# A change to a kernel

A Trainium2 kernel in raw Bass. Each change is traced through the code before it is run; then its result is given, and at the end why.

## The inputs

From the reference program:

~~~python
D_MODEL = 1024
BATCH = 1
SEQ = 1024
DEPTH = 1
DEC_BATCH = 8
DEC_SEQ = 8
PAST_LEN = 1024
PAGE_SIZE = 128
HEAD_DIM = 64
N_ATT_HEADS = 8
ATT_WIDTH = N_ATT_HEADS * HEAD_DIM
N_ML_HEADS = 8
ML_WIDTH = N_ML_HEADS * HEAD_DIM
DIL_GROUPS = ((128, 1), (512, 4), (2048, 16))
W_MAX = max(w for w, _ in DIL_GROUPS)
ML_CHUNK = 64
CONV_W = 4
N_MEM = 256
N_X_HEADS = 4
X_HEAD_DIM = D_MODEL // N_X_HEADS
D_FF = -(-8 * D_MODEL // (3 * 256)) * 256
RMS_EPS = 1e-6
NEG_INIT = -1e30
PROJ_SPLITS = (ATT_WIDTH, ATT_WIDTH, ATT_WIDTH, 2 * ML_WIDTH, ML_WIDTH, ML_WIDTH, N_ML_HEADS, N_ML_HEADS)
N_IN = sum(PROJ_SPLITS)
kernel_name = 'hybrid_dilated_attn_mlstm_decoder_step'
~~~

The reference program's inputs, by name, type and shape:

~~~text
x_prompt: float32 [1, 1024, 1024]
x_sample: float32 [8, 8, 1024]
mem_prompt: float32 [1, 256, 1024]
cache_win_k: float32 [8, 1024, 8, 64]
cache_win_v: float32 [8, 1024, 8, 64]
cache_mem_k: float32 [8, 256, 4, 256]
cache_mem_v: float32 [8, 256, 4, 256]
state_conv: float32 [8, 3, 1024]
state_mlstm_C: float32 [8, 8, 64, 64]
state_mlstm_n: float32 [8, 8, 64]
state_mlstm_m: float32 [8, 8]
g_mix: float32 [1024]
w_in: float32 [1024, 3600]
conv_w: float32 [4, 1024]
conv_b: float32 [1024]
b_ig: float32 [8]
b_fg: float32 [8]
b_og: float32 [512]
g_attn_out: float32 [512]
g_mlstm_out: float32 [512]
w_out: float32 [1024, 1024]
g_cross: float32 [1024]
g_mem: float32 [1024]
w_cq: float32 [1024, 1024]
w_ck: float32 [1024, 1024]
w_cv: float32 [1024, 1024]
w_co: float32 [1024, 1024]
g_ffn: float32 [1024]
w_gate: float32 [1024, 2816]
w_up: float32 [1024, 2816]
w_down: float32 [2816, 1024]
g_final: float32 [1024]
~~~

## The kernel

This version passes the check below. Parts that the changes do not touch are left out, as marked.

~~~python
from contextlib import ExitStack
import numpy as np
import concourse.bass as bass
from concourse import mybir
F32 = mybir.dt.float32
F32R = mybir.dt.float32r
ALU = mybir.AluOpType
ACT = mybir.ActivationFunctionType
AX_X = mybir.AxisListType.X
P = 128
D = 1024
KB = D // P
SEQ = 1024
DB, DT = 8, 8
NS = DB * DT
N = SEQ + NS
TT = 9
PAST = 1024
H, HD = 8, 64
NP = H // 2
AW = H * HD
NMEM, XH, XD = 256, 4, 256
# ... lines 23 to 28 left out
NC = SEQ // P
G_MIX, G_CROSS, G_MEM, G_FFN, G_FINAL = 0, 8, 16, 24, 32
G_ATT, G_ML, CONV_W, CONV_B, B_OG, N_PAR = 40, 44, 48, 80, 88, 92
def constants():
# ... lines 33 to 42 left out
    rows = lambda x: np.broadcast_to(x.reshape(NP, 1, 2, DT, -1), (NP, 2, 2, DT, x.shape[-1])).reshape(P, -1)
# ... lines 44 to 70 left out
def build(nc, A, O):
    with ExitStack() as ctx:
        def sem(name):
            return ctx.enter_context(nc.semaphore(name))
        PS = ctx.enter_context(nc.psum_tensor("psum", [P, 8, 512], F32))
        BASE = 16512
        AT = {"ident": 0, "ones": 128, "params_T": 256, "eps": 352, "small": 360, "sample_q_wide": 512,
              "sample_k_new": 2560, "sample_v_new": 2816, "scratch": 3328, "weights": 7680, "x_hi": 13824, "x_lo": 22528,
              "wide": 31232, "end": 52992}
        def sb(name, *shape, at=None, dt=F32):
            at = AT[name] if at is None else at
            return nc.alloc_sbuf_tensor_at(name, list(shape), dt, offset=BASE + 4 * at)
        HB = sb("wide", P, AT["end"] - AT["wide"])
        XT0 = sb("residual_T_first", P, KB * N, at=AT["wide"])
        BIG = KB * N
        XTF = sb("residual_T", P, KB * N, at=AT["wide"] + BIG + 4352)
        XHI, XLO = (sb(n, P, KB * N, dt=F32R) for n in ("x_hi", "x_lo"))
        XN = sb("work_1", P, KB * N, at=AT["x_hi"])
        XW = sb("work_2", P, KB * N, at=AT["x_lo"])
        WRT = sb("weights_work", P, 6144, at=AT["weights"])
# ... lines 91 to 95 left out
        SC = sb("scratch", P, 4352)
# ... lines 97 to 103 left out
        SMALL = sb("small", P, 96)
        XT_DRAM = nc.dram_tensor("residual_T_dram", [P, KB * N], F32, kind="Internal").ap()
        def cut(t, start, *shape):
            n = int(np.prod(shape))
            v = t[:, start:start + n]
            if len(shape) == 2:
                return v.rearrange("p (a b) -> p a b", b=shape[1])
            if len(shape) == 3:
                return v.rearrange("p (a b c) -> p a b c", b=shape[1], c=shape[2])
            return v
# ... lines 114 to 137 left out
        def stored(ins):
            ins.then_inc(out_stored, 16)
            stores[0] += 1
# ... lines 141 to 153 left out
        def proj_load(sp, views, blocks, n0, nk=KB, start=0):
# ... lines 155 to 169 left out
        def take(dve, dst, j, b, nr, scale, chunks):
            dve.wait_ge(z_ready, b + 1)
            for c, (t0, w) in enumerate(chunks):
                out, src, r = dst[:, j, t0:t0 + w], PS[:, 3 * (b % 2) + c, 0:w], nr[:, t0:t0 + w]
# ... lines 174 to 195 left out
        def products(s, x, nk, chunks, before=lambda k: None, slot=None, k0=0):
# ... lines 197 to 217 left out
        def square(act, src, k, cols, j0):
            if j0 + k >= 2:
                act.wait_ge(sq_summed, j0 + k - 1)
            nc.scalar.activation(nsq[:, (j0 + k) % 2, 0:cols], src[:, k, 0:cols], ACT.Square).then_inc(sq_ready, 1)
        def add_square(dve, acc, k, cols, j0):
            dve.wait_ge(sq_ready, j0 + k + 1)
            if k:
                dve.wait_ge(sq_summed, j0 + k)
                nc.vector.tensor_tensor(acc[:, 0:cols], acc[:, 0:cols], nsq[:, (j0 + k) % 2, 0:cols], ALU.add).then_inc(sq_summed, 1)
            else:
                nc.vector.tensor_copy(acc[:, 0:cols], nsq[:, (j0 + k) % 2, 0:cols]).then_inc(sq_summed, 1)
        def high(src, hi, k, cols, gain):
            nc.scalar.activation(hi[:, k, 0:cols], src[:, k, 0:cols], ACT.Copy, scale=PAR[:, gain + k:gain + k + 1]).then_inc(n_high, 1)
        def low(dve, src, hi, lo, k, cols, gain, s0):
            dve.wait_ge(n_high, s0 + k + 1)
            nc.vector.scalar_tensor_tensor(out=lo[:, k, 0:cols], in0=src[:, k, 0:cols], scalar=PAR[:, gain + k:gain + k + 1],
                                           in1=hi[:, k, 0:cols].bitcast(F32), op0=ALU.mult, op1=ALU.subtract).then_inc(n_low, 1)
# ... lines 235 to 252 left out
        def sums_hooks(pe, acc, summed, sums, n, first, tail, s0=None):
# ... lines 254 to 265 left out
        def load_inputs(sp):
            sp.dma_start(IDENT[:, :], A["ident"]).then_inc(x_landed[0], 16)
# ... lines 268 to 270 left out
            sp.dma_start(xs[0:NS, TT - 1, :], A["x_sample"].rearrange("b t d -> (b t) d")).then_inc(x_landed[2], 16)
            row = lambda a: a.rearrange("(k p) -> k p", p=P)
            for a, r, n in (("g_mix", G_MIX, 8), ("g_cross", G_CROSS, 8), ("g_mem", G_MEM, 8), ("g_ffn", G_FFN, 8),
                            ("g_final", G_FINAL, 8), ("g_attn_out", G_ATT, 4), ("g_mlstm_out", G_ML, 4),
                            ("conv_b", CONV_B, 8), ("b_og", B_OG, 4)):
                sp.dma_start(par_rows[r:r + n, :], row(A[a])).then_inc(par_landed, 16)
            sp.dma_start(par_rows[CONV_W:CONV_W + 32, :], A["conv_w"].rearrange("j (k p) -> (j k) p", p=P)).then_inc(par_landed, 16)
# ... lines 278 to 302 left out
        def cache_copy(eng, b, which):
            o, a = (("win_k_s", "cache_win_k"), ("win_v_s", "cache_win_v"))[which]
            eng.dma_start(O[o][b, 0:PAST].rearrange("(p r) h d -> p (r h d)", p=P),
                          A[a][b].rearrange("(p r) h d -> p (r h d)", p=P)).then_inc(cache_stored, 16)
# ... lines 307 to 340 left out
        def kv_store(sp):
            bias_load(sp, 0)
            wk, wv = (O[n][0].rearrange("(t p) h d -> p t (h d)", p=P) for n in ("win_k_p", "win_v_p"))
            for t in range(TT):
                sp.wait_ge(kv_taken, 2 * t + 1)
                if t < TT - 1:
                    sp.dma_start(wk[:, t, :], k_stage[:, t % 4, :]).then_inc(k_stored[t % 4], 16)
                    sp.wait_ge(kv_taken, 2 * t + 2)
                    stored(sp.dma_start(wv[:, t, :], vtok[:, t, :]))
                else:
                    sp.wait_ge(kv_taken, 2 * t + 2)
                    for b in range(DB):
                        rows = slice(b * DT, (b + 1) * DT)
                        sp.dma_start(O["win_k_s"][b, PAST:PAST + DT].rearrange("t h d -> t (h d)"),
                                     k_stage[rows, t % 4, :]).then_inc(k_stored[t % 4], 16)
                        stored(sp.dma_start(O["win_v_s"][b, PAST:PAST + DT].rearrange("t h d -> t (h d)"), VNEW[rows, :]))
# ... lines 357 to 359 left out
        def q_wide_pool(pool):
            chains["pool"](nc.gpsimd.memset(QX[:, :, :, :], 0.0))
            for e in range(2):
                rows = slice(HD * e, HD * e + HD)
                for odd in range(2):
                    c0 = 16 * odd + DT * e
                    chains["pool"](nc.gpsimd.tensor_copy(QX[rows, :, odd::2, c0:c0 + DT],
                                                         aq[rows, :, SEQ:N].rearrange("p j (b t) -> p j b t", t=DT)[:, :, odd::2]))
# ... lines 368 to 378 left out
        def bias_load(sp, p):
            sp.dma_start(bias_tab[p % 2], A["prompt_bias"][2 * p:2 * p + 2].rearrange("h p n -> p h n")).then_inc(tab_landed[p % 2], 16)
# ... lines 381 to 388 left out
        def att_tensor(pe):
            def scores(u):
# ... lines 391 to 393 left out
                for g, n in key_groups(u):
                    for e in range(2):
                        rows = slice(HD * e, HD * e + HD)
                        mm = nc.tensor.matmul(PS[:, 2 * e + g, 0:n * P], aq[rows, p, qb * P:(qb + 1) * P],
                                              ak[rows, p, 512 * g:512 * g + n * P], start=True, stop=True, tile_position=(HD * e, 0))
# ... lines 399 to 410 left out
            def values(u):
# ... lines 412 to 415 left out
                for j in range(qb + 1):
                    for e in range(2):
                        mm = nc.tensor.matmul(PS[HD * e:HD * e + HD, 6 + u % 2, 0:P], vtok[:, j, (2 * p + e) * HD:(2 * p + e + 1) * HD],
                                              prob_T[:, u % 2, e, j * P:(j + 1) * P], start=(j == 0), stop=(j == qb),
                                              tile_position=(0, HD * e))
# ... lines 421 to 428 left out
        amax, asum, arec, negm = (SMALL[:, 8 * i:8 * i + 8] for i in range(4))
        def att_vector(dve):
            def logits(u):
# ... lines 432 to 438 left out
                for e in range(2):
                    i = 2 * (u % 4) + e
                    nc.vector.tensor_tensor_reduce(
                        logit[u % 3][e][:, 0:w], PS[:, 2 * e:2 * e + 2, :].rearrange("p a b -> p (a b)")[:, 0:w],
                        bias_tab[p % 2][:, e, SEQ - w:SEQ], -1.0, -3 * NEG, ALU.add, ALU.min, negm[:, i:i + 1]).then_inc(logit_ready, 1)
            def scale(u, e):
# ... lines 445 to 448 left out
                nc.vector.tensor_scalar(x, x, arec[:, i:i + 1], None, ALU.mult).then_inc(prob_scaled, 1)
# ... lines 450 to 488 left out
        att_sums = sb("att_sums", P, N, at=AT["sample_q_wide"] + NP * DB * 32)
# ... lines 490 to 492 left out
        def att_squares_pool(pool):
# ... lines 494 to 496 left out
            chain(nc.gpsimd.tensor_tensor(acc, cat[:, 0, 0:SEQ], cat[:, 0, 0:SEQ], ALU.mult))
            for k in range(1, NP):
                chain(nc.gpsimd.tensor_tensor(att_square, cat[:, k, 0:SEQ], cat[:, k, 0:SEQ], ALU.mult))
                last = nc.gpsimd.tensor_tensor(acc, acc, att_square, ALU.add)
# ... lines 501 to 506 left out
        V1W = HD + 1
        WIDE = 96
        VPAD = 32
        v1 = cut(XN, VPAD, TT, H * V1W)
        v1_flat = cut(XN, 0, VPAD + TT * H * V1W)
        ML0 = VPAD + TT * H * V1W
# ... lines 513 to 518 left out
        colx = cut(XN, ML0 + 3112, TT, 3, H)
        dec = cut(XN, ML0 + 3328, NP, NC + DB)
        gate_small = sb("gate_small", P, 56, at=AT["small"] + 96)
# ... lines 522 to 524 left out
        gate_w = cut(WRT, 5120, KB, P)
# ... lines 526 to 530 left out
        conv_tail = SMALL[:, 72:96].rearrange("p (k j) -> p k j", k=KB)
# ... lines 532 to 534 left out
        tail_stage = cut(WRT, 4 * N, D)
        gw_landed, gate_ready, ml_landed = sem("gw_landed"), sem("gate_ready"), sem("ml_landed")
        def ml_loads(sp):
            sp.wait_ge(gw_zeroed, 1)
            wv = w_view(A["w_in"])
# ... lines 540 to 543 left out
        def ml_early_loads(sp):
            sp.wait_ge(out_stored, 16 * mark["kv"])
            sp.wait_ge(o_ready, len(UNITS))
            with nc.allow_non_contiguous_dma(reason="small tables and columns"):
                for dst, src in ((restart[0:H], A["restart"]),
                                 (bgate[0:H, 0:1], A["b_ig"].rearrange("(a b) -> a b", b=1)),
                                 (bgate[32:32 + H, 0:1], A["b_fg"].rearrange("(a b) -> a b", b=1)),
                                 (mrow[0:H, NC:NC + DB], A["state_mlstm_m"].rearrange("b h -> h b")),
                                 (state_rows[0:DB * 3], A["state_conv"].rearrange("b j c -> (b j) c"))):
                    sp.dma_start(dst, src).then_inc(ml_early, 16)
        def ml_tables(sp):
            sp.wait_ge(phase_done, 4 * PH["ml_proj"])
            with nc.allow_non_contiguous_dma(reason="small tables"):
                for dst, src in ((head_sel[0:H].rearrange("p a b -> p (a b)"), A["head_sel"]),
                                 (pair_sel[0:H].rearrange("p a b -> p (a b)"), A["pair_sel"]),
                                 (causal, A["causal"]), (sample_causal[0:NS], A["sample_causal"]),
                                 (batch_sel[0:NS], A["batch_sel"])):
                    sp.dma_start(dst, src).then_inc(ml_landed, 16)
# ... lines 562 to 569 left out
        def gates_vector(dve):
            dve.wait_ge(gate_ready, 1)
            for c, (t0, w) in enumerate(CHUNKS):
                for r in (slice(0, H), slice(32, 32 + H)):
                    last = nc.vector.tensor_tensor(g_raw[r, t0:t0 + w], PS[r, c, 0:w], nr[r, t0:t0 + w], ALU.mult)
# ... lines 575 to 600 left out
        def v1_pool(pool):
            chains["pool"](nc.gpsimd.memset(v1_flat[:, 0:VPAD], 0.0))
            nc.gpsimd.memset(v1[:, :, :].rearrange("p t (h d) -> p (t h) d", h=H)[:, :, HD:V1W], 1.0)
            nc.gpsimd.memset(cst[:, :, :], 0.0)
        def conv_store(sp):
            sp.wait_ge(ct_taken, 3)
            for b in range(DB):
                r = b * DT + DT - 3
                stored(sp.dma_start(O["conv_s"][b], mrows_stage[r:r + 3, :]))
            mark["conv_rows"] = stores[0]
        def conv_tail_store(sp):
            sp.wait_ge(ct_taken, 3 + TT + 2)
            stored(sp.dma_start(O["conv_p"][0], tail_stage[0:3, :]))
# ... lines 614 to 619 left out
        def conv_block(dve, k):
# ... lines 621 to 625 left out
            chain(nc.vector.tensor_scalar(acc[:, 0:SEQ], qk[:, k, 0:SEQ], conv_weight(3, k), conv_bias(k), ALU.mult, ALU.add))
            for j in (2, 1, 0):
                s = 3 - j
                last = nc.vector.scalar_tensor_tensor(out=acc[:, s:SEQ], in0=qk[:, k, 0:SEQ - s], scalar=conv_weight(j, k),
                                                      in1=acc[:, s:SEQ], op0=ALU.mult, op1=ALU.add)
# ... lines 631 to 637 left out
        def conv_vector(dve):
            dve.wait_ge(pool_made, CONV_X)
            dve.wait_ge(ct_taken, 1)
            for j in (3, 2, 1, 0):
                for k in range(2 * NP):
                    x = conv_x[:, k, :, j:j + DT]
                    if j == 3:
                        last = nc.vector.tensor_scalar(conv_s[:, k], x, conv_weight(j, k), conv_bias(k), ALU.mult, ALU.add)
                    else:
                        last = nc.vector.scalar_tensor_tensor(out=conv_s[:, k], in0=x, scalar=conv_weight(j, k), in1=conv_s[:, k],
                                                              op0=ALU.mult, op1=ALU.add)
# ... lines 649 to 665 left out
        def gate_bias_vector(dve):
            dve.wait_ge(ml_early, 16 * 5)
            dve.wait_ge(gates_read, 1)
            nc.vector.tensor_scalar(gi[0:H], g_raw[0:H], bgate[0:H, 0:1], None, ALU.add)
            nc.vector.tensor_scalar(gf[0:H], g_raw[32:32 + H], bgate[32:32 + H, 0:1], None, ALU.add).then_inc(gate_rows, 1)
# ... lines 671 to 673 left out
        def gate_sums_vector(dve):
# ... lines 675 to 678 left out
            nc.vector.tensor_tensor_scan(gb[0:H], restart[0:H], gf[0:H], 0.0, ALU.mult, ALU.add)
        def gate_maxima_vector(dve):
            nc.vector.tensor_tensor_scan(gm[0:H, 0:SEQ], gf[0:H, 0:SEQ], gi[0:H, 0:SEQ], NEG, ALU.add, ALU.max)
            for b in range(DB):
                t = slice(SEQ + b * DT, SEQ + (b + 1) * DT)
                last = nc.vector.tensor_tensor_scan(gm[0:H, t], gf[0:H, t], gi[0:H, t], mrow[0:H, NC + b:NC + b + 1],
                                                    ALU.add, ALU.max)
# ... lines 686 to 695 left out
        def gate_rows_vector(dve):
            nc.vector.tensor_copy(rows4[64:64 + H, :], gw[0:H])
            nc.vector.tensor_tensor(chunk3(rows4[96:96 + H]), chunk3(gw[0:H]),
                                    chunk3(rows4[0:H])[:, :, P - 1:P].to_broadcast([H, NC, P]), ALU.add)
            nc.vector.tensor_tensor(batch3(rows4[96:96 + H]), batch3(gw[0:H]),
                                    batch3(rows4[0:H])[:, :, DT - 1:DT].to_broadcast([H, DB, DT]), ALU.add)
            nc.vector.tensor_tensor(dkrow[0:H, 0:NC], rows4[0:H, P - 1:SEQ:P], mrow[0:H, 0:NC], ALU.add)
            nc.vector.tensor_tensor(dkrow[0:H, NC:], rows4[0:H, SEQ + DT - 1:N:DT], mrow[0:H, NC:], ALU.add).then_inc(gate_rows, 1)
        def gate_keep_vector(dve):
# ... lines 705 to 708 left out
            nc.vector.tensor_tensor(chunk3(g8), chunk3(g8), m8[:, 0:NC].unsqueeze(2).to_broadcast([H, NC, P]), ALU.add)
            chain(nc.vector.tensor_tensor(batch3(g8), batch3(g8), m8[:, NC:].unsqueeze(2).to_broadcast([H, DB, DT]), ALU.add))
# ... lines 711 to 752 left out
        def mix_turn_scalar(act):
            chain = chains["act"]
            def take(g):
                n = P if g != TT - 1 else NS
                act.wait_ge(ct_turned, 3 + g + 1)
                nc.scalar.activation(v1[0:n, g, :].rearrange("p (h d) -> p h d", h=H)[:, :, 0:HD],
# ... lines 759 to 762 left out
            nc.scalar.activation(colx[:, :, 0, :], cols[:, :, 0, :], ACT.Exp)
            nc.scalar.activation(colx[:, :, 1, :], cols[:, :, 1, :], ACT.Exp, scale=-1.0)
            chain(nc.scalar.activation(colx[:, :, 2, :], cols[:, :, 3, :], ACT.Exp))
            nc.scalar.activation(colx[:, :, 2, :], colx[:, :, 2, :], ACT.Copy, scale=HD ** -0.5)
            act.wait_ge(dec_ready, 1)
            nc.scalar.activation(dec[:, :, :], PS[:, 7, 0:64].rearrange("p (a b) -> p a b", a=NP), ACT.Exp)
# ... lines 769 to 782 left out
                                      PS[0:n, 4 + b, 0:nt * P].rearrange("p (t a x) -> p t a x", t=nt, a=4)[:, :, :, 0:H])\
                    .then_inc(cols_taken, 1)
            for g in range(1, TT):
                take(g)
        def m_store(sp):
            sp.wait_ge(gate_rows, ROWS_MADE)
            with nc.allow_non_contiguous_dma(reason="one value per head"):
                stored(sp.dma_start(O["m_p"].rearrange("a h -> h a"), m_out[0:H, 0:1]))
                stored(sp.dma_start(O["m_s"].rearrange("b h -> h b"), m_out[0:H, 1:1 + DB]))
        lb = cut(SC, 0, H, P)
        la2 = cut(SC, 1024, H, P), cut(SC, 2048, H, P)
        mnum = cut(SC, 3072, H, V1W)
        hout = cut(SC, 3592, H, HD)
        kw = cut(XW, TT * AW + N, AW)
# ... lines 797 to 803 stand in the diff
        n_stage = cut(HB, BIG + 2 * NP * N + 4096, 40)
        n_out = cut(HB, BIG + 2 * NP * N + 4096 + 40, P)
        c_inter, c_inter_read = sem("chunk_inter"), sem("chunk_inter_read")
        c_ready, c_l, c_e, c_a, c_num, c_h, c_ht, c_cat, c_kw, c_upd, c_state = (
            sem(n) for n in ("chunk_scores", "chunk_logits", "chunk_weights", "chunk_a", "chunk_num", "chunk_h",
                             "chunk_h_turned", "chunk_done", "chunk_kw", "chunk_update", "chunk_state"))
        def place(h):
            return 4 * (h % 2) + h // 2
        def scores_tensor(pe, c, n):
            t0 = c * P
            for p in range(NP):
                for e in range(2):
                    rows = slice(HD * e, HD * e + HD)
                    nc.tensor.matmul(PS[0:n, e, p * P:p * P + n], qk[rows, NP + p, t0:t0 + n], qk[rows, p, t0:t0 + n],
                                     start=True, stop=True, tile_position=(HD * e, 0))
# ... lines 819 to 823 left out
        def num_tensor(pe, c, n):
            pe.wait_ge(c_a, c + 1)
            for h in reversed(range(H)):
                b0, v0 = (h % 4) * V1W, c * H * V1W + h * V1W
                mm = nc.tensor.matmul(PS[0:n, 4 + h // 4, b0:b0 + WIDE], la2[c % 2][0:n, place(h), 0:n],
                                      v1_flat[0:n, VPAD + V1W - WIDE + v0:][:, 0:WIDE], start=True, stop=True)
# ... lines 830 to 836 left out
        def chunk_tensor(pe):
            scores_tensor(pe, 0, P)
            for c in range(NC):
                if c:
                    pe.wait_ge(c_state, c)
                for p in range(NP):
                    mm = nc.tensor.matmul(PS[:, 6 + p // 2, (p % 2) * 2 * V1W:(p % 2 + 1) * 2 * V1W], qk[:, p, c * P:(c + 1) * P],
# ... lines 844 to 848 left out
                if c:
                    pe.wait_ge(c_cat, c)
# ... lines 851 to 853 left out
                for p in range(NP):
                    mm = nc.tensor.matmul(PS[:, 6 + p // 2, (p % 2) * 2 * V1W:(p % 2 + 1) * 2 * V1W], kw[:, p * P:(p + 1) * P],
                                          v1[:, c, p * 2 * V1W:(p + 1) * 2 * V1W], start=True, stop=True)
# ... lines 857 to 868 left out
        def chunk_pool(pool, chunks):
            for c in chunks:
                n = P if c < NC else NS
                if 0 < c < NC:
                    pool.wait_ge(c_upd, c)
                nc.gpsimd.tensor_tensor(kw[0:n, :].rearrange("p (h d) -> p h d", h=H),
                                        ktok[0:n, c, :].rearrange("p (h d) -> p h d", h=H),
                                        colx[0:n, c, 2, :].unsqueeze(2).to_broadcast([n, H, HD]), ALU.mult).then_inc(c_kw, 1)
        def chunk_logits(dve, c, n, mask):
            dve.wait_ge(c_ready, c + 1)
            if c and c < NC:
                dve.wait_ge(c_a, c)
            nc.vector.tensor_tensor(lb[0:n, :, 0:n], bank2(n, 2), mask.unsqueeze(1).to_broadcast([n, H, n]), ALU.add).then_inc(c_l, 1)
        def bank2(n, b, banks=2):
            return PS[0:n, b:b + banks, :].rearrange("p a (h t) -> p (a h) t", h=4)[:, :, 0:n]
        def chunk_weights(dve, c, n):
            dve.wait_ge(c_e, c + 1)
            nc.vector.scalar_tensor_tensor(out=la2[c % 2][0:n, :, 0:n], in0=bank2(n, 0), scalar=HD ** -0.5, in1=lb[0:n, :, 0:n],
                                           op0=ALU.mult, op1=ALU.mult).then_inc(c_a, 1)
        def chunk_inter(dve, c, n):
            iw = colx[0:n, c, 0, :].rearrange("p (a h) -> p a h", a=2)
            m4 = mnum[0:n].rearrange("p (a h) d -> p a h d", a=2)
            for a in range(2):
                ins = nc.vector.tensor_tensor(m4[:, a], PS[0:n, 6 + a, 0:4 * V1W].rearrange("p (h d) -> p h d", h=4),
                                              iw[:, a].unsqueeze(2).to_broadcast([n, 4, V1W]), ALU.mult)
            chains["dve"](ins)
        def chunk_output(dve, c, n):
            chain = chains["dve"]
            m4 = mnum[0:n].rearrange("p (a h) d -> p a h d", a=2)
            dve.wait_ge(c_num, c + 1)
            for a in range(2):
                last = nc.vector.tensor_tensor(m4[:, a], PS[0:n, 4 + a, WIDE - V1W:WIDE + 3 * V1W].rearrange("p (h d) -> p h d", h=4),
                                               m4[:, a], ALU.add)
            chain(last)
            chain(nc.vector.tensor_scalar(den[0:n], mnum[0:n, :, HD], -1.0, None, ALU.mult))
            chain(nc.vector.tensor_tensor(den[0:n], den[0:n], mnum[0:n, :, HD], ALU.max))
            chain(nc.vector.tensor_tensor(den[0:n], den[0:n], colx[0:n, c, 1, :], ALU.max))
            chain(nc.vector.reciprocal(rden[0:n], den[0:n]))
            nc.vector.tensor_tensor(hout[0:n], mnum[0:n, :, 0:HD], rden[0:n].unsqueeze(2).to_broadcast([n, H, HD]), ALU.mult)\
                .then_inc(c_h, 1)
        def chunk_place(dve, c, n, t0):
            dve.wait_ge(c_ht, c + 1)
            nc.vector.tensor_tensor(sig_o[:, :, t0:t0 + n], PS[:, 4, :].rearrange("p (j t) -> p j t", j=NP)[:, :, 0:n],
                                    sig_o[:, :, t0:t0 + n], ALU.mult).then_inc(c_cat, 1)
        def state_decay(state, c):
            for e in range(2):
                rows, cs = slice(HD * e, HD * e + HD), slice(V1W * e, V1W * e + V1W)
                last = nc.vector.tensor_tensor(state[rows, :, cs], state[rows, :, cs],
                                               dec[rows, :, c:c + 1].to_broadcast([HD, NP, V1W]), ALU.mult)
            chains["dve"](last)
        def state_add(state, banks, signal):
            for e in range(2):
                rows, cs = slice(HD * e, HD * e + HD), slice(V1W * e, V1W * e + V1W)
                for a in range(2):
                    upd = PS[rows, banks + a, 0:4 * V1W].rearrange("p (j d) -> p j d", j=2)
                    last = nc.vector.tensor_tensor(state[rows, 2 * a:2 * a + 2, cs], upd[:, :, cs], state[rows, 2 * a:2 * a + 2, cs], ALU.add)
            last.then_inc(signal, 1)
        def chunk_vector(dve):
            chunk_logits(dve, 0, P, causal[:, :])
            chunk_weights(dve, 0, P)
            for c in range(NC):
                dve.wait_ge(c_inter, c + 1)
                chunk_inter(dve, c, P)
                nc.vector.memset(SMALL[:, 42:43], 0.0).then_inc(c_inter_read, 1)
                state_decay(cst, c)
                if c + 1 < NC:
                    chunk_logits(dve, c + 1, P, causal[:, :])
                chunk_output(dve, c, P)
                dve.wait_ge(c_upd, c + 1)
                state_add(cst, 6, c_state)
                if c + 1 < NC:
# ... lines 940 to 962 stand in the diff
                qm = q_mask[:, b, :].rearrange("p (j t) -> p j t", j=NP)
                last = nc.gpsimd.tensor_copy(qm[:, :, b * DT:(b + 1) * DT], qk[:, 0:NP, SEQ + b * DT:SEQ + (b + 1) * DT])
            last.then_inc(qm_ready, 1)
        def sample_tensor(pe):
            pe.wait_ge(n_landed, 16)
            nc.tensor.transpose(PS[:, 7, 480:512], n_rows[0:DB * NP, :], IDENT[0:DB * NP, 0:DB * NP]).then_inc(n_turned, 1)
            scores_tensor(pe, NC, NS)
            pe.wait_ge(n_put, 1)
# ... lines 971 to 1002 stand in the diff
            chunk_inter(dve, NC, NS)
            chunk_output(dve, NC, NS)
            chunk_place(dve, NC, NS, SEQ)
            dve.wait_ge(c_kw, NC + 1)
            def masked(b):
                if b >= 2:
                    dve.wait_ge(su_ready, b - 1)
                nc.vector.tensor_scalar(kwm[0:NS, b % 2, :], kw[0:NS, :], batch_sel[0:NS, b:b + 1], None, ALU.mult).then_inc(kwm_ready, 1)
            masked(0)
# ... lines 1012 to 1038 stand in the diff
            mark["state"] = stores[0]
        KT = PAST // P
        kc = cut(XW, 0, KT * AW), cut(XW, KT * AW, KT * AW), cut(HB, BIG + 2 * NP * N, KT * AW)
        kT = cut(HB, BIG, NP, PAST), cut(HB, BIG + 4096, NP, PAST)
        wo = cut(HB, BIG + 8192, 2, 2 * P)
        vc = cut(XN, 0, KT * AW), cut(XN, KT * AW, KT * AW), cut(WRT, 0, KT * AW)
        wl = cut(SC, 0, PAST + NS)
        wbias = cut(SC, PAST + NS, PAST)
        wnew = cut(SC, 2 * PAST + NS, DB // 2 * NS)
        wpt = cut(SC, 2 * PAST + NS + DB // 2 * NS, 9, P)
        kc_landed = [sem(f"kc_landed{i}") for i in range(3)]
        vc_landed = [sem(f"vc_landed{i}") for i in range(3)]
        wb_landed = sem("wb_landed")
        wk_taken = [sem(f"wk_taken{i}") for i in range(2)]
# ... lines 1053 to 1055 left out
        def load_k(sp, b):
            if b >= 3:
                sp.wait_ge(wk_turned, NP * 2 * (b - 2))
            sp.dma_start(kc[b % 3].rearrange("p (t n) -> p t n", n=AW),
                         A["cache_win_k"][b].rearrange("(p t) h d -> p t (h d)", p=P)).then_inc(kc_landed[b % 3], 16)
        def win_load_first(sp):
# ... lines 1062 to 1064 left out
            sp.dma_start(wbias, A["sample_bias"]).then_inc(wb_landed, 16)
            sp.dma_start(wnew, A["sample_new_bias"]).then_inc(wb_landed, 16)
# ... lines 1067 to 1073 left out
        def load_v(eng, b):
            eng.dma_start(vc[b % 3].rearrange("p (t n) -> p t n", n=AW),
                          A["cache_win_v"][b].rearrange("(p t) h d -> p t (h d)", p=P)).then_inc(vc_landed[b % 3], 16)
        def win_tensor(pe):
# ... lines 1078 to 1088 left out
            def scores(b):
# ... lines 1090 to 1095 left out
                for c, w in enumerate((512, 512, NS)):
                    for p in range(NP):
                        x = KNEW[:, p, :] if c == 2 else k[:, p, 512 * c:512 * c + 512]
                        mm = nc.tensor.matmul(PS[32 * p:32 * p + 32, 2 + c, 0:w], QX[:, p, b, :], x,
                                              start=(e == 0), stop=(e == 1), tile_position=(0, 32 * p))
# ... lines 1101 to 1119 left out
            def values(pair):
# ... lines 1121 to 1123 left out
                for e in range(2):
# ... lines 1125 to 1127 left out
                    for t in range(KT + 1):
                        for p in range(NP):
                            rows = slice(32 * p, 32 * p + 32)
                            w, v = (wpt[:, t, rows], vb[:, t, p * P:(p + 1) * P]) if t < KT else \
                                (wpt[0:NS, t, rows], VNEW[:, p * P:(p + 1) * P])
                            mm = nc.tensor.matmul(PS[rows, 7, e * P:(e + 1) * P], w, v, start=(t == 0), stop=(t == KT),
                                                  tile_position=(0, 32 * p))
# ... lines 1135 to 1154 left out
        def take_k(eng, half, b):
            for p in range(NP):
# ... lines 1157 to 1159 left out
                out, src = kT[b % 2][:, p, 512 * half:512 * half + 512], PS[:, half, :]
                ins = nc.vector.tensor_copy(out, src) if half else nc.scalar.activation(out, src, ACT.Copy)
# ... lines 1162 to 1198 left out
        def win_vector(dve):
            chain = chains["dve"]
            def softmax(pair):
# ... lines 1202 to 1206 left out
                nc.vector.tensor_tensor_reduce(wl[:, 0:PAST], PS[:, 2:4, :].rearrange("p a b -> p (a b)"), wbias, -1.0, -3 * NEG,
                                               ALU.add, ALU.min, amax[:, 0:1])
                chain(nc.vector.tensor_tensor_reduce(wl[:, PAST:PAST + NS], PS[:, 4, 0:NS], wnew[:, pair * NS:(pair + 1) * NS],
                                                     -1.0, -3 * NEG, ALU.add, ALU.min, amax[:, 1:2]))
# ... lines 1211 to 1213 left out
                nc.vector.tensor_scalar(wl[:, :], wl[:, :], arec[:, 0:1], None, ALU.mult).then_inc(wp_ready, 1)
            def output(pair):
                dve.wait_ge(wo_turned, pair + 1)
                for e in range(2):
                    b = 2 * pair + e
                    for r in range(2):
                        rows = slice(HD * r, HD * r + HD)
                        c0 = 16 * e + DT * r
                        src = PS[rows, 7, e * P:(e + 1) * P].rearrange("p (j c) -> p j c", j=NP)[:, :, c0:c0 + DT]
                        last = nc.vector.tensor_copy(cat[rows, 0:NP, SEQ + b * DT:SEQ + (b + 1) * DT], src)
# ... lines 1224 to 1234 left out
        ml_sums, ml_square = cut(WRT, 4160, N), cut(WRT, 4160 + N, N // 2)
# ... lines 1236 to 1240 left out
        def ml_squares_pool(pool):
            chain = chains["pool"]
            pool.wait_ge(out_stored, 16 * mark["state"])
            for t0 in (0, N // 2):
                acc = ml_sums[:, t0:t0 + N // 2]
                for k in range(NP):
                    x = sig_o[:, k, t0:t0 + N // 2]
                    if k == 0:
                        last = nc.gpsimd.tensor_tensor(acc, x, x, ALU.mult)
                    else:
                        chain(nc.gpsimd.tensor_tensor(ml_square, x, x, ALU.mult))
                        last = nc.gpsimd.tensor_tensor(acc, acc, ml_square, ALU.add)
# ... lines 1253 to 1268 left out
        def att_tail_vector(dve):
            dve.wait_ge(wo_taken, DB // 2)
            x = cat[:, 0:NP, SEQ:N]
            chains["dve"](nc.vector.tensor_tensor(att_tail_square, x, x, ALU.mult))
            nc.vector.tensor_reduce(att_sums[:, SEQ:N], att_tail_square.rearrange("p k t -> p t k"), AX_X, ALU.add)\
                .then_inc(att_tail_ready, 1)
        def out_loads(sp):
            w = [w_view(A["w_out"])]
# ... lines 1277 to 1318 left out
        def out_vector_halves(dve):
# ... lines 1320 to 1327 left out
            for j in range(KB):
                dve.wait_ge(ml_half_ready, j + 1)
                for c, (t0, w) in enumerate(CHUNKS):
                    last = nc.vector.tensor_tensor(out_part[:, 0, t0:t0 + w], PS[:, c, 0:w], nr_ml[:, t0:t0 + w], ALU.mult)
# ... lines 1332 to 1335 left out
                chain(nc.vector.tensor_tensor(XT[:, j], XT[:, j], out_part[:, 0], ALU.add))
# ... lines 1337 to 1339 left out
                for c, (t0, w) in enumerate(CHUNKS):
                    last = nc.vector.tensor_tensor(out_part[:, 1, t0:t0 + w], PS[:, 3 + c, 0:w], nr[:, t0:t0 + w], ALU.mult)
                chain(last)
                nc.vector.tensor_tensor(XT[:, j], XT[:, j], out_part[:, 1], ALU.add).then_inc(z_taken, 1)
# ... lines 1344 to 1354 left out
        mk_tok = cut(sb("mem_k_tok", P, 2 * D, at=AT["sample_q_wide"]), 0, 2, D)
        mkT = cut(HB, BIG, KB, NMEM)
        mv_tok = cut(HB, BIG + 2048, 2, D)
        mhi = cut(sb("mem_hi", P, KB * NMEM, at=AT["wide"] + 6144, dt=F32R), 0, KB, NMEM)
        mlo = cut(sb("mem_lo", P, KB * NMEM, at=AT["wide"], dt=F32R), 0, KB, NMEM)
# ... lines 1360 to 1362 left out
        def mem_load(sp):
            sp.wait_ge(n_low, J["att"][2] + NP)
            sp.dma_start(mem_tok[:, :, :], A["mem_prompt"][0].rearrange("(t p) d -> p t d", p=P)).then_inc(mem_landed, 16)
# ... lines 1366 to 1381 left out
        def mem_squares_pool(pool):
            chain = chains["pool"]
            pool.wait_ge(mem_taken, 4)
            chain(nc.gpsimd.tensor_tensor(macc, mem_T[:, 0], mem_T[:, 0], ALU.mult))
            for k in range(1, KB):
                chain(nc.gpsimd.tensor_tensor(mem_square, mem_T[:, k], mem_T[:, k], ALU.mult))
                last = nc.gpsimd.tensor_tensor(macc, macc, mem_square, ALU.add)
# ... lines 1389 to 1398 left out
        def mkv_turn_tensor(pe):
            for g in range(8):
                src, t, half = (mkT, mvT)[g // 4], g % 4 // 2, g % 2
                for j in range(4):
                    mm = nc.tensor.transpose(PS[:, g, j * P:(j + 1) * P], src[:, 4 * half + j, t * P:(t + 1) * P], IDENT[:, :])
# ... lines 1404 to 1409 left out
        def mkv_store(sp):
            sp.wait_ge(mkv_taken, 8)
            for name, src in (("mem_k", mk_tok), ("mem_v", mv_tok)):
                stored(sp.dma_start(O[name][0].rearrange("(t p) h d -> p t (h d)", p=P), src[:, :, :]))
            mark["mkv"] = stores[0]
        cq = cat
        yhi = cut(sb("cross_hi", P, KB * N, at=AT["wide"], dt=F32R), 0, KB, N)
        xl = cut(SC, 0, 2, XH * NMEM)
        xpt = cut(SC, 2048, 2, 8 * P)
        xmax, xsum, xrec = SMALL[:, 48:56], SMALL[:, 56:64], SMALL[:, 64:72]
# ... lines 1420 to 1479 left out
        def cross_vector(dve):
# ... lines 1481 to 1494 left out
            for t in range(NC):
# ... lines 1496 to 1499 left out
                nc.vector.tensor_tensor(x3, x3, xrec[:, s4:s4 + 4].unsqueeze(2).to_broadcast([P, XH, NMEM]), ALU.mult).then_inc(xn_ready, 1)
# ... lines 1501 to 1505 left out
        ck = cut(WRT, 0, 3, 2 * D)
# ... lines 1507 to 1541 left out
        def xsample_tensor(pe):
# ... lines 1543 to 1557 left out
            for quad in range(2):
# ... lines 1559 to 1584 left out
                for i in range(4):
                    vb = cv[:, i, :].rearrange("p (t n) -> p t n", n=D)
                    c0 = (i % 2) * XD
                    for m in range(2):
                        for h in range(XH):
                            rows = slice(32 * h, 32 * h + 32)
# ... lines 1591 to 1598 left out
        def sample_out(quad, k, x):
            i, half, t0 = k // 2, k % 2, SEQ + (4 * quad + k // 2) * DT
            src = PS[:, 6 + k // 4, (k % 4) * P:(k % 4 + 1) * P].rearrange("p (h c) -> p h c", h=XH)
            return x[:, half::2, t0:t0 + DT], src[:, :, DT * i:DT * i + DT]
        def xsample_scalar(act):
# ... lines 1604 to 1613 left out
            for quad in range(2):
# ... lines 1615 to 1626 left out
                for k in range(KB):
                    out, src = sample_out(quad, k, yhi)
                    last = nc.scalar.activation(out, src, ACT.Copy)
                last.then_inc(yo_high, 1)
        def xsample_vector(dve):
            for quad in range(2):
# ... lines 1633 to 1638 left out
                nc.vector.tensor_scalar(yl[:, :], yl[:, :], xrec[:, 0:1], None, ALU.mult).then_inc(yn_ready, 1)
# ... lines 1640 to 1669 left out
        def ffn_vector(dve, nb, n0, q0):
            for i in range(nb):
# ... lines 1672 to 1677 left out
                for c, (t0, w) in enumerate(CHUNKS):
                    last = nc.vector.tensor_tensor(silu_g[:, q % 2, t0:t0 + w], PS[:, c, 0:w], nr[:, t0:t0 + w], ALU.mult)
# ... lines 1680 to 1684 left out
                for c, (t0, w) in enumerate(CHUNKS):
                    last = nc.vector.tensor_tensor(up_r[:, t0:t0 + w], PS[:, 3 + c, 0:w], nr[:, t0:t0 + w], ALU.mult)
# ... lines 1687 to 1689 left out
                nc.vector.tensor_tensor(silu_g[:, q % 2], silu_g[:, q % 2], up_r, ALU.mult).then_inc(prod_ready, 1)
# ... lines 1691 to 1698 left out
        f_norm = cut(SMALL, 0, 3, 3)
# ... lines 1700 to 1750 left out
        def last_vector(dve):
            n0, s0 = NB[f"down{LAST}"], J["final"][0]
            def add_squares(i):
# ... lines 1754 to 1757 left out
                if j:
                    dve.wait_ge(sq_summed, s0 + i)
                    nc.vector.tensor_tensor(acc, acc, sq, ALU.add).then_inc(sq_summed, 1)
# ... lines 1761 to 1764 left out
            def scale(c, tiles):
                dve.wait_ge(rnorm_ready, J["final"][1] + c + 1)
                dve.wait_ge(y_taken, KB * (c + 1))
                for a in tiles:
                    n = TILES[c][a][1]
                    y = y_tok[c % 2][0:n, a, :]
                    nc.vector.tensor_scalar(y, y, f_norm[0:n, c, a:a + 1], None, ALU.mult).then_inc(y_scaled, 1)
            for i, (c, j) in enumerate(STEPS):
# ... lines 1773 to 1777 left out
                nc.vector.tensor_tensor(x, PS[:, i % 4, 0:w], x, ALU.add).then_inc(z_taken, 1)
# ... lines 1779 to 1784 left out
        def last_scalar(act):
            z0, s0 = NB["ffn0"] + KB * LAST, J["final"][0]
            def take(i):
# ... lines 1788 to 1792 left out
                src = PS[:, 4 + i % 2, 0:3 * P].rearrange("p (a d) -> p a d", d=P)
                last = nc.scalar.activation(y[:, 0:full], src[:, 0:full], ACT.Copy)
                if full < 3:
                    last = nc.scalar.activation(y[0:NS, full], src[0:NS, full], ACT.Copy)
                last.then_inc(y_taken, 1)
            def token_norms(c):
                act.wait_ge(bcast_ready, J["final"][1] + c + 1)
                full = sum(1 for _, n in TILES[c] if n == P)
                parts = [(P, slice(0, full))] + ([(NS, slice(full, 3))] if full < 3 else [])
# ... lines 1802 to 1824 left out
        def out_store(sp):
            yp = O["y_p"][0].rearrange("(t p) d -> p t d", p=P)
            for c in range(3):
                for a, (t, n) in enumerate(TILES[c]):
                    sp.wait_ge(y_scaled, 3 * c + a + 1)
                    dst = yp[:, t, :] if t < TT - 1 else O["y_s"].rearrange("b t d -> (b t) d")
# ... lines 1831 to 1846 left out
        chains = {}
        px, px_square = cut(HB, BIG, N), cut(HB, BIG + N, N)
        px_ready, x_squared, x_summed = sem("pool_squares"), sem("x_squared"), sem("x_summed")
        def x_squares_pool(pool):
            chain = chains["pool"]
            chain(nc.gpsimd.tensor_tensor(px, x0[:, 4], x0[:, 4], ALU.mult))
            for k in range(5, KB):
                chain(nc.gpsimd.tensor_tensor(px_square, x0[:, k], x0[:, k], ALU.mult))
                last = nc.gpsimd.tensor_tensor(px, px, px_square, ALU.add)
# ... lines 1856 to 1858 left out
        def x_sum_vector(dve):
            for k in range(4):
                dve.wait_ge(x_squared, k + 1)
                if k:
                    dve.wait_ge(x_summed, k)
                    nc.vector.tensor_tensor(nacc, nacc, nsq[:, k % 2], ALU.add).then_inc(x_summed, 1)
# ... lines 1865 to 1868 left out
            nc.vector.tensor_tensor(nacc, nacc, px, ALU.add).then_inc(x_summed, 1)
        block = ctx.enter_context(nc.Block())
        @block.sync
        def _(sp):
            load_inputs(sp)
            win = A["w_in"]
# ... lines 1875 to 1901 left out
            proj_load(sp, [w_view(A["w_ck"])], 8, NB["mk"])
            proj_load(sp, [w_view(A["w_cv"])], 8, NB["mv2"])
            proj_load(sp, [w_view(A["w_cq"])], 2, NB["cq"])
            mkv_store(sp)
            proj_load(sp, [w_view(A["w_cq"])], 8, NB["cq"], start=2)
            xsample_load(sp)
            proj_load(sp, [w_view(A["w_co"])], 8, NB["co"])
            for g, (nb, q0) in enumerate(groups):
                proj_load(sp, [w_view(A[w], q0 * P) for w in ("w_gate", "w_up")], 2 * nb, NB[f"ffn{g}"])
                proj_load(sp, [w_view(A["w_down"], 0, q0 * P, nb)], KB, NB[f"down{g}"], nb)
# ... lines 1912 to 2028 left out
        def _(dve):
# ... lines 2030 to 2038 left out
            proj_split_take(dve, aq, 4, NB["aq"], nr, 2, HD ** -0.5)
# ... lines 2040 to 2114 left out
        @block.gpsimd
        def _(pool):
            c = chains["pool"] = Chain(pool, pool_step)
            for name in order:
                if name == "att_proj":
                    x_squares_pool(pool)
                elif name == "ml_proj":
                    att_squares_pool(pool)
                    conv_x_pool(pool)
                elif name == "mem_proj":
                    ml_squares_pool(pool)
                    mem_squares_pool(pool)
                elif name == "kv":
                    q_wide_pool(pool)
# ... lines 2129 to 2135 stand in the diff
                    chunk_pool(pool, [NC])
                elif name == "cross":
                    xsample_pool(pool)
                c.meet()
_INS = ['x_prompt', 'x_sample', 'mem_prompt', 'cache_win_k', 'cache_win_v', 'cache_mem_k', 'cache_mem_v', 'state_conv',
        'state_mlstm_C', 'state_mlstm_n', 'state_mlstm_m', 'g_mix', 'w_in', 'conv_w', 'conv_b', 'b_ig', 'b_fg', 'b_og',
        'g_attn_out', 'g_mlstm_out', 'w_out', 'g_cross', 'g_mem', 'w_cq', 'w_ck', 'w_cv', 'w_co', 'g_ffn', 'w_gate', 'w_up',
        'w_down', 'g_final']
_OUTS = [('y_p', (1, SEQ, D)), ('y_s', (DB, DT, D)), ('win_k_p', (1, SEQ, H, HD)), ('win_v_p', (1, SEQ, H, HD)),
         ('conv_p', (1, 3, D)), ('C_p', (1, H, HD, HD)), ('n_p', (1, H, HD)), ('m_p', (1, H)),
         ('mem_k', (1, NMEM, XH, XD)), ('mem_v', (1, NMEM, XH, XD)), ('win_k_s', (DB, PAST + DT, H, HD)),
         ('win_v_s', (DB, PAST + DT, H, HD)), ('conv_s', (DB, 3, D)), ('C_s', (DB, H, HD, HD)), ('n_s', (DB, H, HD)),
         ('m_s', (DB, H))]
def kernel(**inputs):
# ... lines 2150 to 2155 left out
    for name, a in given.items():
        arrays[f"in_{name}_dram"] = a
        ins[name] = nc.dram_tensor(f"in_{name}_dram", a.shape, F32, kind="ExternalInput").ap()
# ... lines 2159 to 2163 left out
~~~

## The check

Each version is built for the chip and then run in the instruction-level simulator with its race detector on. The run must end, and the outputs must be finite and agree with the reference within bounds. A version can fail by a data race, a semaphore race, a deadlock, NaN or inf, wrong values, a read of memory that it has not written, or a refusal by the build. The simulator fills memory that was never written with NaN and refuses most reads of bytes that still belong to an earlier tile.

## Change 1, to the kernel above

~~~diff
--- before.py
+++ after.py
@@ -797,7 +797,7 @@
         cst = cut(XN, ML0 + 3448, NP, 2 * V1W)
         den = SMALL[:, 16:24]
         rden = SMALL[:, 24:32]
-        sample_c = cut(WRT, 0, DB, NP * 2 * V1W)
+        sample_c = cut(WRT, 0, DB, NP * V1W)
         q_mask = cut(HB, BIG + 2 * NP * N, DB, NP * NS)
         kwm = cut(SC, 2048, 2, AW)
         n_rows = cut(HB, BIG + 2 * NP * N + DB * NP * NS, P)
@@ -940,23 +940,18 @@
                     chunk_weights(dve, c + 1, P)
                 chunk_place(dve, c, P, c * P)
             dve.wait_ge(c_state, NC)
-        sc_zeroed, sc_landed, n_turned, n_put, qm_ready, kwm_ready, su_ready, su_done, n_ready, n_rows_ready = (
-            sem(n) for n in ("sc_zeroed", "sc_landed", "n_turned", "n_put", "q_mask_ready", "kwm_ready", "sample_update",
+        sc_landed, n_turned, n_put, qm_ready, kwm_ready, su_ready, su_done, n_ready, n_rows_ready = (
+            sem(n) for n in ("sc_landed", "n_turned", "n_put", "q_mask_ready", "kwm_ready", "sample_update",
                              "sample_state", "n_ready", "n_rows_ready"))
         sc4 = sample_c[:, :, :].rearrange("p b (j d) -> p b j d", j=NP)
         def sample_state_load(sp):
-            sp.wait_ge(sc_zeroed, 1)
-            src = A["state_mlstm_C"].rearrange("b (j e) k v -> e k b j v", e=2)
+            src = A["state_mlstm_C"].rearrange("b h k v -> b (h k) v").rearrange("b (j q) v -> q b j v", q=P)
             with nc.allow_non_contiguous_dma(reason="rows of 64 floats"):
-                for e in range(2):
-                    for b in range(DB):
-                        sp.dma_start(sc4[HD * e:HD * e + HD, b, :, V1W * e:V1W * e + HD], src[e, :, b]).then_inc(sc_landed, 16)
+                for b in range(DB):
+                    sp.dma_start(sc4[:, b, :, 0:HD], src[:, b]).then_inc(sc_landed, 16)
             sp.wait_ge(phase_done, 4 * PH["chunks"])
             sp.dma_start(n_rows[0:DB * NP, :], A["state_mlstm_n"].rearrange("b (j e) k -> (b j) (e k)", e=2)).then_inc(n_landed, 16)
         n_landed = sem("n_landed")
-        def sample_pool(pool):
-            chains["pool"](nc.gpsimd.memset(sample_c[:, :, :], 0.0))
-            nc.gpsimd.memset(SMALL[:, 40:41], 0.0).then_inc(sc_zeroed, 1)
         def q_mask_pool(pool):
             chains["pool"](nc.gpsimd.memset(q_mask[:, :, :], 0.0))
             for b in range(DB):
@@ -971,32 +966,29 @@
             pe.wait_ge(qm_ready, 1)
             for p in range(NP):
                 for b in range(DB):
-                    mm = nc.tensor.matmul(PS[0:NS, 6 + p // 2, (p % 2) * 2 * V1W:(p % 2 + 1) * 2 * V1W],
-                                          q_mask[:, b, p * NS:(p + 1) * NS], sc4[:, b, p, :], start=(b == 0), stop=(b == DB - 1))
+                    for e in range(2):
+                        rows, at = slice(HD * e, HD * e + HD), (p % 2) * 2 * V1W + e * V1W
+                        nc.tensor.matmul(PS[0:NS, 6 + p // 2, at:at + V1W], q_mask[rows, b, p * NS:(p + 1) * NS],
+                                         sc4[rows, b, p, :], start=(b == 0), stop=(b == DB - 1), tile_position=(HD * e, 0))
             num_tensor(pe, NC, NS)
             turn_h_tensor(pe, NC, NS)
             for b in range(DB):
                 pe.wait_ge(kwm_ready, b + 1)
-                bank = 4 + 2 * (b % 2)
-                if b == 0:
-                    pe.wait_ge(c_cat, NC + 1)
                 if b >= 2:
                     pe.wait_ge(su_done, b - 1)
-                for p in range(NP):
-                    mm = nc.tensor.matmul(PS[:, bank + p // 2, (p % 2) * 2 * V1W:(p % 2 + 1) * 2 * V1W],
-                                          kwm[0:NS, b % 2, p * P:(p + 1) * P], v1[0:NS, NC, p * 2 * V1W:(p + 1) * 2 * V1W],
-                                          start=True, stop=True)
+                for h in range(H):
+                    p, rows = h // 2, slice(HD * (h % 2), HD * (h % 2) + HD)
+                    mm = nc.tensor.matmul(PS[rows, 6 + b % 2, p * V1W:(p + 1) * V1W], kwm[0:NS, b % 2, h * HD:(h + 1) * HD],
+                                          v1[0:NS, NC, h * V1W:(h + 1) * V1W], start=True, stop=True,
+                                          tile_position=(0, HD * (h % 2)))
                 mm.then_inc(su_ready, 1)
             pe.wait_ge(n_ready, 1)
             nc.tensor.transpose(PS[0:(DB + 1) * NP, 0, 0:P], n_stage[:, 0:(DB + 1) * NP], IDENT[:, :]).then_inc(n_rows_ready, 1)
         def sample_vector(dve):
             chain = chains["dve"]
             dve.wait_ge(n_turned, 1)
-            dve.wait_ge(sc_landed, 16 * 16)
-            for e in range(2):
-                rows = slice(HD * e, HD * e + HD)
-                last = nc.vector.tensor_copy(sc4[rows, :, :, V1W * e + HD], PS[rows, 7, 480:512].rearrange("p (b j) -> p b j", b=DB))
-            last.then_inc(n_put, 1)
+            dve.wait_ge(sc_landed, 16 * DB)
+            nc.vector.tensor_copy(sc4[:, :, :, HD], PS[:, 7, 480:512].rearrange("p (b j) -> p b j", b=DB)).then_inc(n_put, 1)
             chunk_logits(dve, NC, NS, sample_causal[0:NS])
             chunk_weights(dve, NC, NS)
             dve.wait_ge(c_num, NC + 1)
@@ -1012,27 +1004,28 @@
             for b in range(DB):
                 if b + 1 < DB:
                     masked(b + 1)
-                state_decay(sc4[:, b], NC + b)
+                chain(nc.vector.tensor_tensor(sc4[:, b], sc4[:, b], dec[:, :, NC + b:NC + b + 1].to_broadcast([P, NP, V1W]), ALU.mult))
                 dve.wait_ge(su_ready, b + 1)
-                state_add(sc4[:, b], 4 + 2 * (b % 2), su_done)
+                upd = PS[:, 6 + b % 2, 0:4 * V1W].rearrange("p (j d) -> p j d", j=NP)
+                nc.vector.tensor_tensor(sc4[:, b], upd, sc4[:, b], ALU.add).then_inc(su_done, 1)
             dve.wait_ge(su_done, DB)
+            nc.vector.tensor_copy(n_stage[:, 0:DB * NP].rearrange("p (b j) -> p b j", b=DB), sc4[:, :, :, HD])
             for e in range(2):
                 rows = slice(HD * e, HD * e + HD)
-                nc.vector.tensor_copy(n_stage[rows, 0:DB * NP].rearrange("p (b j) -> p b j", b=DB), sc4[rows, :, :, V1W * e + HD])
                 last = nc.vector.tensor_copy(n_stage[rows, DB * NP:(DB + 1) * NP], cst[rows, :, V1W * e + HD])
             last.then_inc(n_ready, 1)
             dve.wait_ge(n_rows_ready, 1)
             nc.vector.tensor_copy(n_out[0:(DB + 1) * NP, :], PS[0:(DB + 1) * NP, 0, 0:P]).then_inc(n_out_ready, 1)
         n_out_ready = sem("n_out_ready")
         def state_store(sp):
-            cs, cp = (O[n].rearrange("b (j e) k v -> e k b j v", e=2) for n in ("C_s", "C_p"))
+            cp = O["C_p"].rearrange("b (j e) k v -> e k b j v", e=2)
+            cs = O["C_s"].rearrange("b h k v -> b (h k) v").rearrange("b (j q) v -> q b j v", q=P)
             with nc.allow_non_contiguous_dma(reason="rows of 64 floats"):
                 for e in range(2):
                     stored(sp.dma_start(cp[e, :, 0], cst[HD * e:HD * e + HD, :, V1W * e:V1W * e + HD]))
                 for b in range(DB):
                     sp.wait_ge(su_done, b + 1)
-                    for e in range(2):
-                        stored(sp.dma_start(cs[e, :, b], sc4[HD * e:HD * e + HD, b, :, V1W * e:V1W * e + HD]))
+                    stored(sp.dma_start(cs[:, b], sc4[:, b, :, 0:HD]))
             sp.wait_ge(n_out_ready, 1)
             stored(sp.dma_start(O["n_s"].rearrange("b (j e) k -> (b j) (e k)", e=2), n_out[0:DB * NP, :]))
             stored(sp.dma_start(O["n_p"].rearrange("b (j e) k -> (b j) (e k)", e=2), n_out[DB * NP:(DB + 1) * NP, :]))
@@ -2129,7 +2122,6 @@
                 elif name == "gates":
                     v1_pool(pool)
                 elif name == "chunks":
-                    sample_pool(pool)
                     chunk_pool(pool, range(NC))
                 elif name == "sample":
                     q_mask_pool(pool)
~~~

### Trace

**Step 1. The hunks in order.**
- `sample_c` shrinks from `DB, NP*2*V1W` (8 x 520) to `DB, NP*V1W` (8 x 260), at offset 0 of WRT.
- Semaphore `sc_zeroed`, its wait in `sample_state_load`, and `sample_pool` are removed. The state load becomes one 128-partition DMA per batch, 8 in all.
- The inter matmuls of `sample_tensor` are split by `e` into row tiles 0 and 64, both writing `PS[0:NS, 6 + p // 2, ...]`.
- The update matmuls become 8 per batch, in column tiles 0 and 64, in bank `6 + b % 2`. The wait `c_cat >= NC + 1` is removed.
- `sample_vector`: the wait is now `16 * DB`; one copy of n; decay and add on all 128 partitions; n_stage is copied at once.
- `state_store`: one store per batch for C_s.
- The gpsimd block loses its call to `sample_pool(pool)`.

**Step 2. Shapes and the load.** `sc4` is now [128, 8, 4, 65]. The source is `"b h k v -> b (h k) v"`, then `"b (j q) v -> q b j v"` with q = 128. Row index h*64 + k equals j*128 + q, so h = 2j + e and q = 64e + k. That puts even heads on partitions 0-63 and odd heads on 64-127, as in the old layout. Each DMA moves [128, 4, 64] into `sc4[:, b, :, 0:HD]`; partitions are dim 0 on the SBUF side. The store uses the same mapping.

**Step 3. Are there bytes that nobody writes, now that the memset is gone?** Per (b, j) there are 65 columns. Columns 0..63 come from the DMA and column 64 from `tensor_copy(sc4[:, :, :, HD], PS[:, 7, 480:512]...)`. The transpose of `n_rows[0:32]` gives [128, 32] with (b j) columns and (e k) partitions, which matches. Eight loads of 16 give 128, and the wait is `16 * DB` = 128. The matmuls wait on `n_put`, which follows that wait. No byte of the 2080 columns is read unwritten.

**Step 4. What did the removed `sc_zeroed` wait also order?** The increment sat in the pool's "chunks" phase, after the `c.meet()` of the earlier phases. It therefore kept the DMA into WRT behind earlier users of WRT. The load now starts wherever the sync queue reaches it. The calls in the sync block and the buffers at WRT 0..4N are left out. A race with earlier WRT contents is possible but cannot be settled from the printed lines.

**Step 5. The inter matmuls, run by hand.** For p = 0 the bank is 6 and `at` = 0 for e = 0, 65 for e = 1. Operands: `q_mask[0:64]` with `sc4[0:64]`, then rows 64:128 with `tile_position=(64, 0)`. Partitions match the row tile, and the output is at most 65 columns. Those shapes are legal.

Order of issue:
- b=0, e=0: start=True, columns 0..64.
- b=0, e=1: start=True, columns 65..129.
- b=1, e=0: start=False, columns 0..64.
- b=1, e=1: start=False, columns 65..129.
- the same until b=7.

Two accumulation groups are open at once in bank 6 on partitions 0-63. Does the second start disturb the first? The Trainium skill's PSUM page says a first matmul clears the written bits of the whole 2 KiB bank over the quadrants it writes, not merely its own columns. The second instruction writes partitions 0-63, the same two quadrants, so it clears the bits of columns 0..64 that the first had just set. At b=1, e=0, start is False and the bit is clear, so the matmul overwrites. The partial sum of b=0 for e=0 is lost. The e=1 group keeps its own bits, since no start follows it until p=1.

**Step 6. Does the lost term matter?** `q_mask` is zeroed, then receives for batch b only the columns `b * DT:(b + 1) * DT`. The b=0 product is thus non-zero only in token rows 0..7, and the b=1 product has zeros there. After the overwrite, rows 0..7 of the even head hold 0, and b=2..7 add 0. The last trip, b=7, fills rows 56..63 correctly. The same happens for p=1 (columns 130..194 and 195..259), and for p=2, 3 in bank 7. Between p=0 and p=1 the groups are closed, and a start clears bits and not data, so p=0's data survives that.

`chunk_inter(dve, NC, NS)` then multiplies these columns by `colx[..., 0, :]` into `mnum`, value columns and normaliser alike. Batch 0 of the samples loses the state's contribution in all four even heads. `chunk_output` uses it for `hout`, and `chunk_place` puts it into `sig_o`, which feeds the output projection and y_s. The values stay finite: the denominator is still the maximum with `colx[0:n, c, 1, :]`, an exponential.

**Step 7. Two row tiles in one bank.** Tiles (0, 0) and (64, 0) write the same bank and quadrants back to back with no wait. The PSUM page forbids simultaneous access by different row tiles, leaves the ordering to software, and reports collisions or silently wrong sums on the chip. `scores_tensor` puts e into separate banks. This is a second fault at the same place; whether the race detector follows row tiles within one engine is not shown.

**Step 8. The update matmuls.** For b=0, bank 6: h=0 writes partitions 0..63 columns 0..64; h=1 writes 64..127; h=7 writes 64..127 columns 195..259. Both column tiles use row group 0, since `kwm[0:NS]` starts at partition 0. Each group is one matmul with start and stop, so cleared bits lose nothing.

Bank 6 was last read by `chunk_inter`, which DVE issues and whose last instruction passes through `chains["dve"]` before `masked(0)` signals `kwm_ready`. Bank 7's reader is the a=1 instruction of that pair, the one chained. Reuse at b=2 waits `su_done >= 1`, and at b=7 `su_done >= 6`, which follows the add of b=5 on bank 7. The removed `c_cat` wait protected bank 4, which updates no longer write.

**Step 9. The vector side.** Decay is chained, then the add waits `su_ready >= b + 1`. The add takes one PSUM input and one SBUF input, both from partition 0. The n_stage copy comes after `su_done >= DB`. The stores wait `su_done >= b + 1`. The loop leaves `mm` unassigned in the inter part, but `num_tensor` assigns its own. The store count goes through `stored`, so `mark["state"]` follows the smaller number.

**Step 10. Weighing.** The lost accumulation of step 5 is fixed by program order and occurs on every schedule. The row-tile bank conflict of step 7 and the unordered load of step 4 could be reported as races earlier, but each depends on something not shown. The forecast is finite wrong values in y_s for the first sample batch, with a reported race as the main alternative.

Verdict before the run: it gives wrong values (chance of passing: 4 in 100).

### Result

The version failed with a data race.

~~~text
PsumBankConflict: PSUM bank conflict (core 0): PE WRITE(psum) and the earlier PE WRITE(psum) both use PSUM bank 6, partitions 0-31, and nothing orders them: the earlier instruction is PE instruction #3323 and engine PE is only synchronized with PE instructions through #3306. PSUM collision: two Tensor Engine matmuls from different row tiles (stationary operands at SBUF partitions 0 and 64, tiling mode 64x64) write the same PSUM bank quadrant (partitions 0-63 and 0-63) without ordering. The PE array runs different row tiles of one tiling mode concurrently; on trn2 this is NRT error 1004 (PSUM_COLLISION) at 4 or more fp32 columns per matmul and silently wrong sums at 1-2 columns.
Prior Instruction I-3278 :  PE Matmult wait:S[q_mask_ready]>=1 out=[dt.float32@psum_set+3072:[[4096, 64], [1, 65]]] in=[dt.float32@weights_work_56_set:[[6144, 64], [1, 65]], dt.float32@wide_49_set+17408:[[21760, 64], [1, 64]]] start_tensor_calc=True stop_tensor_calc=False tile_size=(64, 64) tile_position=(0, 0) 
Current Instruction I-3279 :  PE Matmult out=[dt.float32@psum_set+3137:[[4096, 64], [1, 65]]] in=[dt.float32@weights_work_56_set+393216:[[6144, 64], [1, 65]], dt.float32@wide_49_set+1410048:[[21760, 64], [1, 64]]] start_tensor_calc=True stop_tensor_calc=False tile_size=(64, 64) tile_position=(64, 0) 
~~~

## Trying a fix

Step 7 found it: I-3278 and I-3279 are its tiles (0, 0) and (64, 0), e=0 and e=1 of p=0 in bank 6. One bank per e cures that and step 5's cleared partial sums; `chunk_inter` must then read heads 2p + e.

~~~diff
--- before.py
+++ after.py
@@ -886,7 +886,7 @@
             nc.vector.scalar_tensor_tensor(out=la2[c % 2][0:n, :, 0:n], in0=bank2(n, 0), scalar=HD ** -0.5, in1=lb[0:n, :, 0:n],
                                            op0=ALU.mult, op1=ALU.mult).then_inc(c_a, 1)
-        def chunk_inter(dve, c, n):
-            iw = colx[0:n, c, 0, :].rearrange("p (a h) -> p a h", a=2)
-            m4 = mnum[0:n].rearrange("p (a h) d -> p a h d", a=2)
+        def chunk_inter(dve, c, n, heads="(a h)"):
+            iw = colx[0:n, c, 0, :].rearrange(f"p {heads} -> p a h", a=2)
+            m4 = mnum[0:n].rearrange(f"p {heads} d -> p a h d", a=2)
             for a in range(2):
                 ins = nc.vector.tensor_tensor(m4[:, a], PS[0:n, 6 + a, 0:4 * V1W].rearrange("p (h d) -> p h d", h=4),
@@ -968,6 +968,6 @@
                 for b in range(DB):
                     for e in range(2):
-                        rows, at = slice(HD * e, HD * e + HD), (p % 2) * 2 * V1W + e * V1W
-                        nc.tensor.matmul(PS[0:NS, 6 + p // 2, at:at + V1W], q_mask[rows, b, p * NS:(p + 1) * NS],
+                        rows, at = slice(HD * e, HD * e + HD), p * V1W
+                        nc.tensor.matmul(PS[0:NS, 6 + e, at:at + V1W], q_mask[rows, b, p * NS:(p + 1) * NS],
                                          sc4[rows, b, p, :], start=(b == 0), stop=(b == DB - 1), tile_position=(HD * e, 0))
             num_tensor(pe, NC, NS)
@@ -993,5 +993,5 @@
             chunk_weights(dve, NC, NS)
             dve.wait_ge(c_num, NC + 1)
-            chunk_inter(dve, NC, NS)
+            chunk_inter(dve, NC, NS, "(h a)")
             chunk_output(dve, NC, NS)
             chunk_place(dve, NC, NS, SEQ)
~~~

Bank 6 now takes only row tile 0 and bank 7 only row tile 64, and each bank has one group open at a time, so no start clears a live sum. The four groups end at column 260, within the bank. The new risk is the head order, which the "(h a)" view turns back for `mnum` and `colx`. The load of step 4 got past its writes before the reported matmul, so a hidden race there is unlikely. Chance of passing: 88 in 100.

The patched version passed the check.

The pass confirms that the split loop, with one bank per `e` and the `"(h a)"` view, runs clean and gives right values; it was not run on a chip. The patch cures the fault and adds no wait. No hunk was tested alone. The forecast's "bank 7 only row tile 64" holds for the inter loop only: for odd `b` the update matmuls write bank `6 + b % 2` = 7 from `kwm[0:NS]`, row tile 0, after `kwm_ready`.

## Why change 1 failed

The deciding rule, in the PSUM page of the Trainium skill and in the message, is that different row tiles of one tiling mode run concurrently and may not write one bank and quadrant together without ordering. Disjoint columns do not help. The earlier kernel used one matmul over all 128 rows per `p` and `b`, so no pair of row tiles existed in this loop.

The fault is real on a chip too: with 65 fp32 columns the page and the message give error 1004 (not run).

The trace in hindsight. Step 10 went wrong. Step 7 had found the very pair, two row tiles "back to back with no wait" in one bank, but closed with "whether the race detector follows row tiles within one engine is not shown", and step 10 ranked it below the lost sum as something that "depends on something not shown". The doubt about the detector was true to the printed text, but the ranking was wrong: `tile_position=(HD * e, 0)`, one bank index and no wait are all printed, the PSUM page calls the overlap an error, and the check runs a race detector and fails a version for a data race. The conflict arises at the second inter matmul, before any output can be compared.

The bit-clearing of steps 5 and 6 is sound by the PSUM page, but its wrong values were never reached (not run). The patched version removes that fault too: within each bank the groups now run one after another over `p`.

Step 4's open question about the load into `weights` was not met: the patched version also lacks `sc_zeroed`, and passes.

To carry over. When a full-height matmul is split into row tiles of one tiling mode, check that no two of the tiles write the same PSUM bank and quadrant unless a wait or an explicit drain orders them; separate columns of one bank and quadrant are not enough, and such a conflict is met before wrong values are compared.
